# A change to a kernel

A Trainium2 kernel in raw Bass for eight cores. Each change is traced through the code before it is run; then its result is given, and at the end why.

## The inputs

From the reference program:

~~~python
D_MODEL = 2048
BATCH = 8
SEQ = 2048
DEPTH = 1
CHUNK = 64
Q_BLOCK = 128
EPS = 1e-6
MIX_WIDTH = D_MODEL
DA_HEADS = 8
DA_V_DIM = (MIX_WIDTH // 2) // DA_HEADS
DA_QK_DIM = DA_V_DIM // 2
DA_WIDTH = DA_HEADS * DA_V_DIM
DA_QK_WIDTH = DA_HEADS * 2 * DA_QK_DIM
ML_HEADS = 4
ML_HEAD_DIM = (MIX_WIDTH // 2) // ML_HEADS
ML_WIDTH = ML_HEADS * ML_HEAD_DIM
CONV_K = 4
D_FF = 4 * D_MODEL
PLE_DIM = 256
SPLIT_SIZES = (DA_QK_WIDTH, DA_QK_WIDTH, DA_WIDTH,
               ML_WIDTH, ML_WIDTH, ML_WIDTH, ML_WIDTH, ML_HEADS, ML_HEADS,
               D_MODEL, D_MODEL)
IN_COLS = sum(SPLIT_SIZES)
NEG_INF = -1e30
kernel_name = 'hybrid_diffattn_mlstm_block'
def setup_inputs(seed: int = 0) -> dict:
    key = jax.random.key(seed)
    ks = jax.random.split(key, 24)
    f32 = jnp.float32
    def nrm(k, shape, scale):
        return jax.random.normal(k, shape, f32) * scale
    def gain(k, shape):
        return 1.0 + 0.05 * jax.random.normal(k, shape, f32)
    return {
        'x': nrm(ks[0], (BATCH, SEQ, D_MODEL), 1.0),
        'p': nrm(ks[1], (DEPTH, BATCH, SEQ, PLE_DIM), 1.0),
        'g_mix': gain(ks[2], (DEPTH, D_MODEL)),
        'w_in': nrm(ks[3], (DEPTH, D_MODEL, IN_COLS), D_MODEL ** -0.5),
        'conv_w': nrm(ks[4], (DEPTH, CONV_K, 2 * ML_WIDTH), CONV_K ** -0.5),
        'conv_b': nrm(ks[5], (DEPTH, 2 * ML_WIDTH), 0.02),
        'b_i': nrm(ks[6], (DEPTH, ML_HEADS), 0.1) - 1.0,
        'b_f': nrm(ks[7], (DEPTH, ML_HEADS), 0.5) + 3.0,
        'lam_q1': nrm(ks[8], (DEPTH, DA_QK_DIM), 0.1),
        'lam_k1': nrm(ks[9], (DEPTH, DA_QK_DIM), 0.1),
        'lam_q2': nrm(ks[10], (DEPTH, DA_QK_DIM), 0.1),
        'lam_k2': nrm(ks[11], (DEPTH, DA_QK_DIM), 0.1),
        'da_sub_g': gain(ks[12], (DEPTH, DA_V_DIM)),
        'ml_norm_g': gain(ks[13], (DEPTH, ML_WIDTH)),
        'w_pa': nrm(ks[14], (DEPTH, DA_WIDTH, D_MODEL), DA_WIDTH ** -0.5),
        'w_pb': nrm(ks[15], (DEPTH, ML_WIDTH, D_MODEL), ML_WIDTH ** -0.5),
        'w_o': nrm(ks[16], (DEPTH, D_MODEL, D_MODEL), D_MODEL ** -0.5),
        'g_mlp': gain(ks[17], (DEPTH, D_MODEL)),
        'w_up': nrm(ks[18], (DEPTH, D_MODEL, D_FF), D_MODEL ** -0.5),
        'w_down': nrm(ks[19], (DEPTH, D_FF, D_MODEL), D_FF ** -0.5),
        'g_ple': gain(ks[20], (DEPTH, D_MODEL)),
        'w_ple_gate': nrm(ks[21], (DEPTH, D_MODEL, D_MODEL), D_MODEL ** -0.5),
        'w_ple_proj': nrm(ks[22], (DEPTH, PLE_DIM, D_MODEL), PLE_DIM ** -0.5),
        'g_final': gain(ks[23], (D_MODEL,)),
    }
~~~

## The kernel

This version passes the check below. Parts that the changes do not touch are left out, as marked.

~~~python
import math
from contextlib import ExitStack
import numpy as np
import concourse.bass as bass
import concourse.mybir as mybir
from concourse.bass_utils import run_bass_kernel_spmd
F32 = mybir.dt.float32
BF16 = mybir.dt.bfloat16
AF = mybir.ActivationFunctionType
ALU = mybir.AluOpType
AX = mybir.AxisListType
S = 2048
# ... lines 13 to 15 left out
LAMBDA_INIT = 0.8 - 0.6 * math.exp(0.0)
C_AQ, C_AK, C_AV, C_MQ, C_MK, C_MV, C_MO, C_MI, C_MF, C_GA, C_GB = (
# ... lines 18 to 23 stand in the diff
        self.handle = handle
        self.step = step
# ... lines 26 to 28 left out
    def next(self, key):
        self.n += self.step
        assert key not in self.seen, key
        self.seen[key] = self.n
        return self.handle, self.step
    def at(self, key):
        return self.handle, (self.step if self.values is None else self.values[key])
# ... lines 36 to 39 left out
        self.engine = engine
        self.past = {}
    def wait_ge(self, handle, value):
        if self.past.get(handle.name, 0) < value:
            self.past[handle.name] = value
            self.engine.wait_ge(handle, value)
class Counts:
# ... lines 47 to 51 left out
    def __call__(self, name, step=1):
        if name not in self.all:
            handle = self.es.enter_context(self.nc.semaphore(name))
            known = None if self.values is None else self.values.get(name, {})
            self.all[name] = Count(handle, step, known)
        return self.all[name]
    def dma(self, name):
        return self("d_" + name, 16)
    def table(self):
# ... lines 61 to 79 stand in the diff
    rows = []
    def add(key, name, idx):
# ... lines 82 to 88 stand in the diff
            add(("wo", half, b), "w_o", b)
    def mlp(half, c, what):
        for b in range(8):
            add((what, half, c, b), "w_" + what, 8 * c + b)
# ... lines 93 to 109 left out
def fill_groups(h):
    out = []
    if 0 < h < 7:
        out += [(("qk", h + 1, t, n), 3.5) for t in range(4) for n in range(2)]
# ... lines 114 to 129 stand in the diff
    quarters = [(g, q, c / 4) for g, c in groups for q in range(4)]
    out = {name: [] for name, _ in places}
    spent, at = 0.0, 0
    for name, upto in places:
        while at < len(quarters) and spent < total * upto - 1e-9:
            g, q, c = quarters[at]
            out[name].append((g, q))
            spent += c
            at += 1
    for g, q, _ in quarters[at:]:
        out[places[-1][0]].append((g, q))
    return out
def attention_steps():
    steps = []
    for s in range(NU + 3):
        h, i = divmod(s, 16)
        parts = []
# ... lines 147 to 159 left out
        parts.sort(key=lambda p: p[1])
# ... lines 161 to 163 left out
    fill = {}
    for h in range(8):
        places = []
        base = 0.0
        for i in range(16):
            s = 16 * h + i
            parts = steps[s]
# ... lines 171 to 176 left out
def mlstm_steps():
    fill = {}
    for h in range(3):
        places = []
        for c in range(16):
            u = 16 * h + c
# ... lines 183 to 188 stand in the diff
        self.nc = nc
        self.es = es
        self.C = Counts(nc, es, values)
        self.map()
        self.steps = attention_steps()
        self.ml_fill = mlstm_steps()
        self.rows = blocks_table()
        self.slot = {key: s for key, _, _, s, _ in self.rows}
        self.drows = dense_rows()
# ... lines 198 to 201 left out
    def map(self):
        nc = self.nc
        def din(name, shape):
            return nc.dram_tensor(name, list(shape), F32, kind="ExternalInput").ap()
# ... lines 206 to 215 left out
        self.in_lam = din("lam", (1, 256))
        self.in_subg = din("sub_g", (1, 128))
# ... lines 218 to 223 stand in the diff
        Y0 = H0 + 32768
        H1 = Y0 + 32768
        AT = H1 + 32768
        Y1 = AT
        M = Y1 + 32768
        STG = M + 32768
        WO = STG + 16384
        SM = WO + 32768
        T = self.tile
# ... lines 233 to 279 left out
        self.gT = T("gT", STG + 14336, [8, 512], F32)
        self.xs = [T(f"xs{i}", AT + 32768 * i, [128, KC, 512], F32) for i in range(2)]
        self.lamt = T("lamt", Y0, [128, 4, 64], F32)
        self.qT = [T(f"qT{b}", Y0 + 8192 * b, [128, S], BF16) for b in range(2)]
        self.kT = [T(f"kT{b}", Y0 + 8192 * b + 4096, [128, S], BF16) for b in range(2)]
# ... lines 285 to 291 stand in the diff
        self.oa = [T(f"oa{i}", AT + 45056 + 4096 * i, [128, 8, 128], F32) for i in range(2)]
        self.yT = T("yT", AT + 53248, [128, 8, 128], BF16)
        self.ys = [T(f"ys{i}", AT + 55296 + 2048 * i, [128, 1024], BF16) for i in range(2)]
        C0 = AT + 59392
        self.junk = T("junk", AT + 81408, [128, 128], BF16)
# ... lines 297 to 301 left out
        self.gaa = T("gaa", GW + 768, [128, 64], F32)
        self.gA2 = T("gA2", GW + 1024, [64, 2], F32)
# ... lines 304 to 309 stand in the diff
        self.mq = [T(f"mq{b}", Y0 + 8192 * b, [128, 2, S], BF16) for b in range(2)]
        self.mk = [T(f"mk{b}", Y0 + 16384 + 8192 * b, [128, 2, S], BF16) for b in range(2)]
        mo = [AT]
# ... lines 313 to 331 left out
        self.ya = [T("ya0", Y0, [128, 8, 1024], BF16), T("ya1", Y1, [128, 8, 1024], BF16)]
# ... lines 333 to 339 stand in the diff
        self.xo = [T(f"xo{i}", Y1 + 2048 * i, [128, 512], F32) for i in range(4)]
        self.sqacc = T("sqacc", WO + 24576, [128, 2, 512], F32)
        self.rstd = T("rstd", WO + 24576 + 4096, [128, 2, 512], F32)
        self.rt = [T(f"rt{i}", STG + 2048 * i, [128, 512], F32) for i in range(3)]
        self.sq2 = [T("sq20", STG + 6144, [128, 512], F32), T("sq21", STG + 14336, [128, 512], F32)]
# ... lines 345 to 347 left out
        self.pb = [self.es.enter_context(nc.psum_tensor(f"pb{i}", [128, 512], F32))[:, :] for i in range(8)]
# ... lines 349 to 359 left out
    def dview(self, key, a=16, b=256):
# ... lines 361 to 363 left out
        if a.values is not None and key in a.values:
            return a.at(key)
        return v.at(key) if v.values is None or key in v.values else a.at(key)
    def tables(self):
        self.gbank = {}
        ring, k = (0, 1, 2, 3, 6, 7), 0
        self.p0 = []
        for t in range(4):
            gs = [("qk", 0, t, 0), ("qk", 0, t, 1)] + [("v", 0, 4 * t + j) for j in range(4)]
# ... lines 373 to 378 left out
        for h in range(8):
            for g, _ in fill_groups(h):
                self.gbank[g] = 6 + k % 2
                k += 1
        for h in range(1, 4):
# ... lines 384 to 396 stand in the diff
                row = rest.pop(0)
                self.dslot[row[0]] = self.dslot[ev[1]]
                self.after[ev[1]] = row
        self.xlist = [g for g in groups if g[0] == "wo"] + [("h2b", kc, tt) for kc in range(KC) for tt in range(2)]
# ... lines 401 to 406 stand in the diff
        if key[0] == "wo":
            return self.C("dve_dtook").at(key)
        return self.C("dve_norm").at(("m1", key[1], 0) if key[2] == 0 else ("m1", key[1]))
    def dense_events(self):
        out = []
        side = []
        def run(n=1):
            for _ in range(n):
                if side:
                    ev = side.pop(0)
                    if ev:
                        out.append(ev)
# ... lines 419 to 422 left out
        def merge(half):
# ... lines 424 to 435 stand in the diff
                        run()
                out.append(("free", ("pab", half, ng)))
# ... lines 438 to 444 left out
        def up(half, c):
# ... lines 446 to 448 left out
        def pg(half):
# ... lines 450 to 489 left out
    def pe(self, e):
        C, pb, pbb = self.C, self.pb, self.pbb
        w = Waiter(e)
        group, score, wt, pv = C("pe_group"), C("pe_score"), C("pe_wt"), C("pe_pv")
# ... lines 494 to 498 left out
        def quarter(g, q, first=False):
            b = self.gbank[g]
            if q == 0:
                bank(b)
                blk = block_of(g)
                w.wait_ge(*C.dma(f"w{self.slot[blk]}").at(blk))
            wv = self.wview(block_of(g))
            for kc in range(4 * q, 4 * q + 4):
                if first:
                    t = g[2]
                    w.wait_ge(*(C("pool_h") if kc % 4 == 3 else C("dve_h")).at((t, kc)))
# ... lines 510 to 516 stand in the diff
                busy[b] = self.evac(g)
        def gate_tokens(t):
# ... lines 519 to 578 left out
        for s, parts in enumerate(self.steps):
# ... lines 580 to 689 left out
        for ev in self.events:
            if ev[0] == "stat":
                _, job, tt = ev
# ... lines 693 to 700 left out
            ts = slice(512 * tt, 512 * tt + 512)
            ns = slice(128 * (m % 2), 128 * (m % 2) + 128)
            b = self.dindex[g] % 6
            o = bank(b)
# ... lines 705 to 711 stand in the diff
                for kc in range(8):
                    w.wait_ge(*C.dma(f"ry0_{kc}" if half == 0 else "ry1_0").at(0))
                    i = e.matmul(o, lhsT=wv[:, kc, ns], rhs=self.ya[half][:, kc, ts], start=kc == 0, stop=kc == 7)
            if kind == "yb":
# ... lines 716 to 718 left out
            if kind == "wo":
                for kc in range(KC):
                    w.wait_ge(*C("dve_merged").at((half, kc, tt)))
# ... lines 722 to 740 left out
    def dblock(self, g):
        kind, half, m = g[0], g[1], g[-2]
        if kind in ("ya", "yb"):
            return ("pab", half, m // 2)
        if kind == "pp":
            return ("pp", half)
        if kind in ("up", "down"):
# ... lines 748 to 754 stand in the diff
        return self.C("pool_sum").at(last)
    def act(self, e):
        C, pb, pbb = self.C, self.pb, self.pbb
        w = Waiter(e)
        took = C("act_took_group")
        def square_x(t, j):
            w.wait_ge(*(C.dma(f"x{(t % 2) * 4 + j // 2}").at(t) if t else C.dma(f"xf{j}").at(0)))
            dst = self.nacc if j == 0 else self.nsq[j % 2]
# ... lines 763 to 768 left out
            e.activation(out=dst, in_=self.xs[t % 2][:, 2 * j:2 * j + 2, :], func=AF.Square).then_inc(*C("act_xsq").next((t, j)))
        def norm_x(t):
            for kc in range(3, 16, 4):
# ... lines 772 to 775 left out
                e.activation(out=x, in_=x, func=AF.Copy, scale=self.gmix[:, kc:kc + 1]).then_inc(*C("act_xs").next((t, kc)))
# ... lines 777 to 782 left out
            e.activation(out=self.nrs, in_=pb[5], func=AF.Ln, bias=self.cst[:, 0:1], scale=1.0 / D).then_inc(*C("act_ln").next(t))
            w.wait_ge(*C("act_ln").at(t))
            e.activation(out=self.nrs, in_=self.nrs, func=AF.Exp, scale=-0.5).then_inc(*C("act_nrs").next(t))
        def take(g):
            w.wait_ge(*C("pe_group").at(g))
            b = self.gbank[g]
            if g[0] == "qk":
                _, h, t, n = g
# ... lines 791 to 794 left out
                dst = (self.qT if n == 0 else self.kT)[h % 2]
                e.activation(out=dst[:, 512 * t:512 * t + 512], in_=pb[b], func=AF.Copy).then_inc(*took.next(g))
            if g[0] == "v":
                _, p, tb = g
                if p == 1 and tb >= 14:
                    w.wait_ge(*C("dve_gates").at("gaa"))
# ... lines 801 to 806 stand in the diff
            w.wait_ge(*C("dve_taps").at((h, kind, n, t)))
            j = 8 * kind + 4 * n + t
# ... lines 809 to 811 left out
            e.activation(out=self.thb, in_=self.acc[j % 2], func=AF.Tanh, scale=16.0 if kind == 0 else 1.0).then_inc(*C("act_thb").next((h, kind, n, t)))
        def conv_taken(g):
            _, h, kind, n, t = g
            j = 8 * kind + 4 * n + t
            if j:
# ... lines 817 to 822 stand in the diff
            if j >= 2:
                w.wait_ge(*C("dve_conv").at((h, (j - 2) // 8, (j - 2) // 4 % 2, (j - 2) % 4)))
            elif h:
                w.wait_ge(*C("dve_conv").at((h - 1, 1, 1, 3)))
            e.activation(out=acc, in_=raw[:, 3:515], func=AF.Identity, bias=self.convb[:, kcg:kcg + 1], scale=self.convw[:, kcg, 3:4]).then_inc(*C("act_acc").next((h, kind, n, t)))
# ... lines 828 to 855 left out
        def gate_step(k):
            gate = C("act_gates")
            if k == 0:
                w.wait_ge(*C("dve_gates").at("absf"))
                w.wait_ge(*C("pool_const").at("one"))
                e.activation(out=self.gab, in_=self.gab, func=AF.Exp, scale=-1.0).then_inc(*gate.next("gexpf"))
# ... lines 862 to 885 left out
        for s, parts in enumerate(self.steps):
# ... lines 887 to 890 left out
            for part, quarters in parts:
                if part[0] == "E":
# ... lines 893 to 902 left out
                    dst = self.e1[s % 3] if m == 0 else self.e2[s % 2]
# ... lines 904 to 944 left out
        def part_b(u):
# ... lines 946 to 956 left out
            e.activation(out=self.mjunk, in_=psN[:, 0:256], func=AF.Square, scale=self.dmr[u % 2][:, 1:2], accum_out=self.ssm[:, u:u + 1]).then_inc(*C("act_hsq").next(u))
        def part_c(u):
# ... lines 959 to 961 left out
            e.activation(out=self.hmb[u % 2], in_=pb[2 + u % 2][:, 0:256], func=AF.Copy, scale=self.dmr[u % 2][:, 4:5]).then_inc(*C("act_hm").next(u))
        def part_d(u):
            h, c = divmod(u, 16)
            w.wait_ge(*C("pe_yb").at(u))
            if u >= 8:
                w.wait_ge(*C.dma(f"yb{(u // 4) % 2}").at(u // 4 - 2))
            for n in range(2):
                e.activation(out=self.ybs[(u // 4) % 2][:, n, 128 * (c % 4):128 * (c % 4) + 128], in_=pbb[2 + u % 2][:, 128 * n:128 * n + 128],
                             func=AF.Copy, scale=self.mlgc[:, 2 * h + n:2 * h + n + 1]).then_inc(*C("act_yb").next((u, n)))
# ... lines 971 to 986 left out
        dtook, sqr = C("act_dtook"), C("act_dsq")
        ups = pgs = wos = 0
        for ev in self.events:
            if ev[0] == "stat":
                _, job, tt = ev
# ... lines 992 to 995 left out
                e.activation(out=self.rstd[:, tt, :], in_=pb[6 + tt], func=AF.Ln, bias=self.cst[:, 0:1], scale=1.0 / D).then_inc(*C("act_dln").next((job, tt)))
                w.wait_ge(*C("act_dln").at((job, tt)))
                e.activation(out=self.rstd[:, tt, :], in_=self.rstd[:, tt, :], func=AF.Exp, scale=-0.5).then_inc(*C("act_rstd").next((job, tt)))
            if ev[0] != "group":
                continue
            g = ev[1:]
# ... lines 1002 to 1015 stand in the diff
                    w.wait_ge(*C("dve_u").at(self.ulist[ups - 3]))
                else:
                    w.wait_ge(*C("pool_sum").at(("wo", 1, 15, 1)))
                if g == ("up", 1, 1, 0, 0):
                    w.wait_ge(*C("pe_dense").at(("pp", 0, 15, 1)))
                    w.wait_ge(*C("dve_res").at(("pp", 0, 15, 1)))
                e.activation(out=self.rt[ups % 3], in_=o, func=AF.Relu).then_inc(*dtook.next(g))
                ups += 1
            if kind == "pg":
                w.wait_ge(*C("pe_dense").at(g))
# ... lines 1026 to 1029 left out
                e.activation(out=self.tg[pgs % 2], in_=o, func=AF.Tanh, scale=0.5).then_inc(*dtook.next(g))
                pgs += 1
            if kind in ("wo", "pp") or (kind == "down" and g[2] == 3):
                k = self.sqindex[g]
                if kind == "wo":
                    src = self.R[:, m, ts] if half == 0 else self.xo[k % 4]
                    buf, back = self.sq[k % 4], 4
                    w.wait_ge(*C("dve_dtook").at(g))
                if kind == "down":
                    src, buf, back = self.R[:, m, ts], self.sq2[k % 2], 2
                    w.wait_ge(*C("dve_dtook").at(g))
# ... lines 1041 to 1048 left out
                elif m > 2 or (m == 2 and back < 4 and self.sqlist[k - back][-2]):
                    w.wait_ge(*C("pool_sum").at(self.sqlist[k - back]))
# ... lines 1051 to 1053 left out
    def dve(self, e):
        C, pb, pbb = self.C, self.pb, self.pbb
        w = Waiter(e)
        took = C("dve_took_group")
        def add_x(t, j):
# ... lines 1059 to 1061 left out
            e.tensor_tensor(out=self.nacc, in0=self.nacc, in1=self.nsq[j % 2], op=ALU.add).then_inc(*C("dve_nacc").next((t, j)))
# ... lines 1063 to 1071 left out
        def take(g):
            w.wait_ge(*C("pe_group").at(g))
            _, h, t, n = g
# ... lines 1075 to 1079 left out
        def conv_last(h, kind, n, t):
            j = 8 * kind + 4 * n + t
            w.wait_ge(*C("act_thb").at((h, kind, n, t)))
            dst = (self.mq if kind == 0 else self.mk)[h % 2]
            e.scalar_tensor_tensor(out=dst[:, n, 512 * t:512 * t + 512], in0=self.thb, scalar=1.0, in1=self.acc[j % 2], op0=ALU.add,
                                   op1=ALU.mult).then_inc(*C("dve_conv").next((h, kind, n, t)))
        def conv(g):
            _, h, kind, n, t = g
# ... lines 1088 to 1206 left out
        for s, parts in enumerate(self.steps):
# ... lines 1208 to 1247 left out
        def part_b(u):
            h, c = divmod(u, 16)
            idx = 4 * c + h
            if c < 15:
                for n in range(2):
# ... lines 1253 to 1257 left out
                    else:
                        w.wait_ge(*C("dve_state").at((u - 1, n)))
                        e.scalar_tensor_tensor(out=self.cst_[:, n, :], in0=self.cst_[:, n, :], scalar=self.Gd[:, idx:idx + 1], in1=pb[4 + n][:, 0:257],
                                               op0=ALU.mult, op1=ALU.add).then_inc(*C("dve_state").next((u, n)))
# ... lines 1262 to 1271 left out
        def part_c(u):
            w.wait_ge(*C("act_hm").at(u))
            if u >= 2:
                w.wait_ge(*C("pe_yb").at(u - 2))
            e.scalar_tensor_tensor(out=self.ybt[u % 2], in0=self.tho[u % 3], scalar=1.0, in1=self.hmb[u % 2], op0=ALU.add, op1=ALU.mult).then_inc(*C("dve_yb").next(u))
# ... lines 1277 to 1290 stand in the diff
        dtook = C("dve_dtook")
        ups = pgs = 0
        xn = 0
        for ev in self.events:
            if ev[0] == "apply":
                _, job, kc = ev
                w.wait_ge(*C("act_rstd").at((job, 1)))
                dst = self.merged if job[1] == "1" else self.hT[1]
                gn = self.gmlp if job[0] == "m" else self.gple
                if kc == 0 and job != "m0":
                    w.wait_ge(*C("pe_dense").at({"m1": ("wo", 1, 15, 1), "p0": ("down", 0, 3, 15, 1), "p1": ("up", 1, 3, 15, 1)}[job]))
# ... lines 1302 to 1314 left out
            if ev[0] == "final":
                _, half, kc = ev
# ... lines 1317 to 1322 left out
            if ev[0] != "group":
                continue
            g = ev[1:]
            kind, half, m, tt = g[0], g[1], g[-2], g[-1]
# ... lines 1327 to 1341 stand in the diff
                w.wait_ge(*C.dma(f"xs{k % 3}").at(k))
                if half == 0:
                    dst = self.R[:, m, ts]
                else:
                    q = self.sqindex[g]
                    dst = self.xo[q % 4]
# ... lines 1348 to 1350 left out
                e.scalar_tensor_tensor(out=dst, in0=o, scalar=0.5, in1=self.xst[k % 3], op0=ALU.mult, op1=ALU.add).then_inc(*dtook.next(g))
            if kind == "up":
                c = g[2]
                w.wait_ge(*C("act_dtook").at(g))
                if m == 0 and tt == 0:
# ... lines 1356 to 1358 left out
                    else:
                        prev = {(0, 1): ("down", 0, 0), (0, 2): ("down", 0, 1), (0, 3): ("down", 0, 2), (1, 0): ("down", 0, 3),
                                (1, 1): ("pg", 0), (1, 2): ("down", 1, 1), (1, 3): ("down", 1, 2)}[(half, c)]
                        w.wait_ge(*C("pe_dense").at(prev + (15, 1)))
                r = self.rt[ups % 3]
                ups += 1
                e.tensor_tensor(out=self.uT[half == 1 and c == 1][:, m, ts], in0=r, in1=r, op=ALU.mult).then_inc(*C("dve_u").next(g[1:]))
            if kind == "down":
                w.wait_ge(*C("pe_dense").at(g))
                if g[2]:
                    w.wait_ge(*dtook.at(("down", half, g[2] - 1, m, tt)))
# ... lines 1370 to 1372 left out
                e.tensor_tensor(out=r, in0=r, in1=o, op=ALU.add).then_inc(*dtook.next(g))
            if kind == "pp":
                tg = self.tg[pgs % 2]
                pgs += 1
                w.wait_ge(*C("act_dtook").at(("pg",) + g[1:]))
                w.wait_ge(*C("pe_dense").at(g))
                e.scalar_tensor_tensor(out=tg, in0=tg, scalar=1.0, in1=o, op0=ALU.add, op1=ALU.mult).then_inc(*dtook.next(g))
                w.wait_ge(*dtook.at(g))
                r = self.R[:, m, ts]
                e.scalar_tensor_tensor(out=r, in0=tg, scalar=0.5, in1=r, op0=ALU.mult, op1=ALU.add).then_inc(*C("dve_res").next(g))
    def pool(self, e):
        C = self.C
        w = Waiter(e)
        const = C("pool_const")
        def load(key, name, idx, slot, before):
            if before is not None:
                w.wait_ge(*before)
            src = self.W[name] if idx is None else self.W[name][idx]
            dst = self.wts[:, slot, :] if slot < 4 else self.wx[:, slot - 4, :]
            e.dma_start(out=dst, in_=src).then_inc(*C.dma(f"w{slot}").next(key))
        def used(key):
            if key.startswith("qk"):
                return C("pe_group").at(("qk", int(key[2:]), 3, 1))
            if key.startswith("vo"):
                return C("pe_vo").at(16 * int(key[2:]) + 15)
# ... lines 1398 to 1403 stand in the diff
            following.setdefault(before, []).append((key, name, idx, slot))
        def loads_after(key):
            for key2, name, idx, slot in following.get(key, ()):
                load(key2, name, idx, slot, used(key))
        def last_of(g):
            if g[0] == "qk" and g[2:] == (3, 1):
# ... lines 1410 to 1415 stand in the diff
        first = [r for r in self.rows if r[4] is None and r[3] < 4]
# ... lines 1417 to 1439 left out
        def load_first(i):
            key, name, idx, slot, _ = first[i]
# ... lines 1442 to 1451 left out
        for key in ("qk0", "v0", "qk1"):
            loads_after(key)
        for s, parts in enumerate(self.steps):
# ... lines 1455 to 1459 left out
            for part, quarters in parts:
                if part[0] == "P" and (s - 3) % 8 == 7:
                    t = s - 3
                    u8 = t // 8
# ... lines 1464 to 1467 left out
                    if u8 >= 2:
                        w.wait_ge(*C("pool_ts").at((u8 - 2, 7)))
                    e.tensor_scalar(out=rst, in0=ssq, scalar1=1.0 / 128.0, scalar2=EPS, op0=ALU.mult, op1=ALU.add).then_inc(*C("pool_r1").next(u8))
                    w.wait_ge(*C("pool_r1").at(u8))
                    e.tensor_tensor(out=rst, in0=rst, in1=self.mhalf, op=ALU.pow).then_inc(*C("pool_r2").next(u8))
                    e.memset(ssq, 0.0).then_inc(*C("pool_ssq").next(u8))
                    w.wait_ge(*C("pool_r2").at(u8))
                    for j in range(8):
                        e.tensor_scalar(out=self.oa[ob][:, j, :], in0=self.oa[ob][:, j, :], scalar1=rst[:, j:j + 1], scalar2=None,
                                        op0=ALU.mult).then_inc(*C("pool_ts").next((u8, j)))
                    if u8:
                        w.wait_ge(*C("pe_ya").at(u8 - 1))
                    w.wait_ge(*C("dve_small").at("lam"))
                    for j in range(8):
                        w.wait_ge(*C("pool_ts").at((u8, j)))
                        e.tensor_tensor(out=self.yT[:, j, :], in0=self.oa[ob][:, j, :], in1=self.subg, op=ALU.mult).then_inc(*C("pool_yt").next((u8, j)))
# ... lines 1484 to 1501 left out
        def part_b(u):
            dm = self.dmr[u % 2]
            w.wait_ge(*C("act_hsq").at(u))
            e.tensor_scalar(out=dm[:, 2:3], in0=self.ssm[:, u:u + 1], scalar1=1.0 / 256.0, scalar2=EPS, op0=ALU.mult, op1=ALU.add).then_inc(*C("pool_h2").next(u))
# ... lines 1506 to 1510 left out
        for key in ("mv1", "mo1"):
            row = [r for r in self.rows if r[0] == key][0]
            load(key, row[1], row[2], row[3], C("act_ya").at(15))
        part_a(0)
        for u in range(NM):
# ... lines 1516 to 1522 stand in the diff
                if name == "A" and u + 1 < NM:
                    part_a(u + 1)
                    if (u + 1) % 16 == 15:
# ... lines 1526 to 1536 stand in the diff
                key, name, idx = self.after[ev[1]]
                load(key, name, idx, self.dslot[key], C("pe_dense").at(self.lastgroup[ev[1]]))
# ... lines 1539 to 1546 left out
            if g in self.sqindex:
# ... lines 1548 to 1555 left out
                e.tensor_tensor(out=a, in0=a, in1=buf, op=ALU.add).then_inc(*total.next(g))
    def halo(self, e, w, g):
        C = self.C
        _, h, kind, n, t = g
# ... lines 1560 to 1567 left out
        else:
            prev = ("mq", h, (j - 1) // 8, (j - 1) // 4 % 2, (j - 1) % 4)
            w.wait_ge(*C("act_took_group").at(prev))
            e.tensor_copy(out=raw[:, 0:3], in_=old[:, 512:515]).then_inc(*C("pool_halo").next((h, kind, n, t)))
    def sp(self, e):
        C = self.C
# ... lines 1574 to 1593 left out
        e.dma_start(out=self.convb, in_=self.in_convb).then_inc(*C.dma("c4").next(0))
        e.dma_start(out=self.mlgc, in_=self.in_mlg).then_inc(*C.dma("c5").next(0))
# ... lines 1596 to 1610 stand in the diff
        w.wait_ge(*C("pool_hr").at(NM - 1))
        for b in range(2):
            w.wait_ge(*C.dma(f"yb{b}").at(14 + b))
        for h in range(8):
            e.dma_start(out=self.ya[0][:, h, :], in_=self.ya_s[0, :, h, :]).then_inc(*C.dma(f"ry0_{h}").next(0))
        for h in range(4):
            e.dma_start(out=self.yb[0][:, 2 * h:2 * h + 2, :], in_=self.yb_s[0, :, 2 * h:2 * h + 2, :]).then_inc(*C.dma(f"ry0_{8 + h}").next(0))
        e.dma_start(out=self.ya[1], in_=self.ya_s[1]).then_inc(*C.dma("ry1_0").next(0))
        e.dma_start(out=self.yb[1], in_=self.yb_s[1]).then_inc(*C.dma("ry1_1").next(0))
        def x_tile(key):
            k = self.xindex[key]
            if k >= 3:
                w.wait_ge(*self.xtaken(self.xlist[k - 3]))
            if key[0] == "wo":
# ... lines 1625 to 1631 stand in the diff
                q = 32 + 2 * m + tt
# ... lines 1633 to 1641 stand in the diff
                if self.xindex[g] + 2 < 64:
                    x_tile(self.xlist[self.xindex[g] + 2])
                if half == 1:
                    q = self.sqindex[g]
                    w.wait_ge(*C("dve_dtook").at(g))
# ... lines 1647 to 1650 left out
            if ev[0] == "final":
                _, half, kc = ev
# ... lines 1653 to 1730 left out
~~~

## The check

Each version is built for the chip and then run in the instruction-level simulator with its race detector on. The run must end, and the outputs must be finite and agree with the reference within bounds. A version can fail by a data race, a semaphore race, a deadlock, NaN or inf, wrong values, a read of memory that it has not written, or a refusal by the build. The simulator fills memory that was never written with NaN and refuses most reads of bytes that still belong to an earlier tile.

## Change 1, to the kernel above

~~~diff
--- before.py
+++ after.py
@@ -18,6 +18,7 @@
     0, 1024, 2048, 3072, 4096, 5120, 6144, 7168, 7172, 7176, 9224)
 NEG = -1.0e30
 NU = 128
+GATE_HEADS = (0, 1, 3, 5, 6)
 NM = 64
 class Count:
     def __init__(self, handle, step, values):
@@ -61,19 +62,19 @@
         return {name: c.seen for name, c in self.all.items()}
 def blocks_table():
     rows = [
-        ("qk0", "w_in", 0, 0, None), ("v0", "w_in", 8, 1, None), ("qk1", "w_in", 1, 2, None),
-        ("v1", "w_in", 9, 3, None),
-        ("qk2", "w_in", 2, 0, "qk0"), ("qk3", "w_in", 3, 1, "v0"), ("v2", "w_in", 10, 2, "qk1"),
-        ("qk4", "w_in", 4, 3, "v1"), ("qk5", "w_in", 5, 0, "qk2"), ("v3", "w_in", 11, 1, "qk3"),
-        ("qk6", "w_in", 6, 2, "v2"), ("qk7", "w_in", 7, 3, "qk4"),
-        ("mv0", "w_in", 20, 0, "qk5"), ("mo0", "w_in", 21, 1, "v3"),
-        ("mq0", "w_in", 12, 2, "qk6"), ("mk0", "w_in", 13, 3, "qk7"),
+        ("qk0", "w_in", 0, 0, None), ("v0", "w_in", 8, 1, None), ("qk1", "w_in", 1, 2, None), ("v1", "w_in", 9, 3, None),
+        ("g0", "w_in", 28, 0, "qk0"), ("qk2", "w_in", 2, 1, "v0"), ("g1", "w_in", 29, 2, "qk1"), ("qk3", "w_in", 3, 3, "v1"),
+        ("v2", "w_in", 10, 0, "g0"), ("qk4", "w_in", 4, 1, "qk2"), ("g2", "w_in", 30, 2, "g1"), ("qk5", "w_in", 5, 3, "qk3"),
+        ("v3", "w_in", 11, 0, "v2"), ("qk6", "w_in", 6, 1, "qk4"), ("g3", "w_in", 31, 2, "g2"), ("qk7", "w_in", 7, 3, "qk5"),
+        ("g4", "w_in", 32, 0, "v3"),
+        ("mo0", "w_in", 21, 1, "qk6"), ("mq0", "w_in", 12, 2, "g3"), ("mk0", "w_in", 13, 3, "qk7"), ("mv0", "w_in", 20, 0, "g4"),
         ("mq1", "w_in", 14, 2, "mq0"), ("mk1", "w_in", 15, 3, "mk0"),
         ("mv1", "w_in", 22, 4, None), ("mo1", "w_in", 23, 5, None),
         ("mq2", "w_in", 16, 2, "mq1"), ("mk2", "w_in", 17, 3, "mk1"),
         ("mv2", "w_in", 24, 0, "vo0"), ("mo2", "w_in", 25, 1, "vo0"),
         ("mq3", "w_in", 18, 2, "mq2"), ("mk3", "w_in", 19, 3, "mk2"),
         ("mv3", "w_in", 26, 4, "vo1"), ("mo3", "w_in", 27, 5, "vo1"),
+        ("g5", "w_in", 33, 2, "mq3"), ("g6", "w_in", 34, 3, "mk3"), ("g7", "w_in", 35, 2, "g5"),
     ]
     return rows
 def dense_rows():
@@ -82,7 +83,6 @@
         rows.append((key, name, idx))
     for half in range(2):
         for ng in range(8):
-            add(("ga", half, ng), "w_in", 28 + ng)
             add(("gb", half, ng), "w_in", 36 + ng)
             add(("pab", half, ng), "w_pab", ng)
         for b in range(8):
@@ -114,16 +114,20 @@
     if h in (0, 2, 4):
         p = h // 2 + 1
         out += [(("v", p, tb), 1.85) for tb in range(16)]
+    if h in GATE_HEADS:
+        out += gate_groups(GATE_HEADS.index(h))
     if h == 7:
         out += mq_groups(0)
     return out
+def gate_groups(blk):
+    return [(("g", blk, n, t), 3.5) for n in range(2) for t in range(4)]
 def mq_groups(h):
     return [(("mq", h, kind, n, t), 3.5) for kind in range(2) for n in range(2) for t in range(4)]
 def block_of(g):
     if g[0] == "qk":
         return f"qk{g[1]}"
-    if g[0] == "v":
-        return f"v{g[1]}"
+    if g[0] in ("v", "g"):
+        return f"{g[0]}{g[1]}"
     return f"mq{g[1]}" if g[2] == 0 else f"mk{g[1]}"
 def spread(groups, places):
     total = sum(c for _, c in groups)
@@ -183,6 +187,11 @@
             places.append(((u, "A"), min(1.0, (c + 0.4) / 13.0)))
             places.append(((u, "B"), min(1.0, (c + 1.0) / 13.0)))
         fill.update(spread(mq_groups(h + 1), places))
+    places = []
+    for c in range(16):
+        places.append(((48 + c, "A"), (c + 0.4) / 15.0))
+        places.append(((48 + c, "B"), (c + 1.0) / 15.0))
+    fill.update(spread([g for blk in range(len(GATE_HEADS), 8) for g in gate_groups(blk)], places))
     return fill
 class Kernel:
     def __init__(self, nc, es, values):
@@ -218,6 +227,7 @@
         self.out = nc.dram_tensor("out", [D, S], F32, kind="ExternalOutput").ap()
         self.ya_s = nc.dram_tensor("ya_s", [2, 128, 8, 1024], BF16).ap()
         self.yb_s = nc.dram_tensor("yb_s", [2, 128, 8, 1024], BF16).ap()
+        self.ga_s = nc.dram_tensor("ga_s", [16, 128, S], F32).ap()
         self.x1_s = nc.dram_tensor("x1_s", [16, 128, 1024], F32).ap()
         o = 8320
         H0 = o
@@ -285,7 +295,7 @@
         self.vv = [T(f"vv{b}", Y0 + 16384 + 8192 * b, [128, 16, 256], BF16) for b in range(2)]
         self.wgif = T("wgif", Y0 + 31744, [128, 16, 8], BF16)
         self.gtok = T("gtok", Y0 + 32256, [128, 16, 8], F32)
-        self.sb = [T(f"sb{i}", (AT, AT + 8192, AT + 69888)[i], [128, S], F32) for i in range(3)]
+        self.sb = [T(f"sb{i}", (AT, AT + 8192, AT + 70144)[i], [128, S], F32) for i in range(3)]
         self.e1 = [T(f"e1{i}", AT + 16384 + 4096 * i, [128, S], BF16) for i in range(3)]
         self.e2 = [T(f"e2{i}", AT + 28672 + 4096 * i, [128, S], BF16) for i in range(2)]
         self.wT = [T(f"wT{i}", AT + 36864 + 4096 * i, [128, 16, 128], BF16) for i in range(2)]
@@ -304,6 +314,7 @@
         self.grow = T("grow", GW + 1152, [1, 9, 64], F32)
         self.gmp = T("gmp", GW + 3584, [1, 68], F32)
         self.gms = T("gms", GW + 3968, [128, 2, 64], F32)
+        self.gst = [T(f"gst{i}", C0 + 4608 + 2048 * i, [128, 512], F32) for i in range(3)]
         self.raw = [T(f"raw{i}", C0 + 2176 * i, [128, 515], F32) for i in range(2)]
         self.acc = [T(f"acc{i}", C0 + 4352 + 2048 * i, [128, 512], F32) for i in range(2)]
         self.thb = T("thb", C0 + 8448, [128, 512], F32)
@@ -333,7 +344,7 @@
         self.yb = [T("yb0", Y0 + 16384, [128, 8, 1024], BF16), T("yb1", Y1 + 16384, [128, 8, 1024], BF16)]
         self.merged = T("merged", M, [128, KC, 1024], BF16)
         self.R = T("res", H0, [128, KC, 1024], F32)
-        self.tmpA = [T(f"tmpA{i}", STG + 2048 * i, [128, 512], F32) for i in range(2)]
+        self.tmpA = [T(f"tmpA{i}", STG + (0, 2048, 14336)[i], [128, 512], F32) for i in range(3)]
         self.tmpB = [T(f"tmpB{i}", STG + 4096 + 2048 * i, [128, 512], F32) for i in range(2)]
         self.xst = [T(f"xst{i}", STG + 8192 + 2048 * i, [128, 512], F32) for i in range(3)]
         self.sq = [T(f"sq{i}", STG + 2048 * i, [128, 512], F32) for i in range(4)]
@@ -384,13 +395,19 @@
             for g, _ in mq_groups(h):
                 self.gbank[g] = 6 + k % 2
                 k += 1
+        for blk in range(len(GATE_HEADS), 8):
+            for g, _ in gate_groups(blk):
+                self.gbank[g] = 6 + k % 2
+                k += 1
+        self.glist = [g for blk in range(8) for g, _ in gate_groups(blk)]
+        self.gindex = {g: k for k, g in enumerate(self.glist)}
         self.events = self.dense_events()
         groups = [ev[1:] for ev in self.events if ev[0] == "group"]
         self.dindex = {g: k for k, g in enumerate(groups)}
         self.lastgroup = {self.dblock(g): g for g in groups}
         self.dslot, self.after = {}, {}
         rest = list(self.drows)
-        for s in (2, 0, 1):
+        for s in (0, 1, 2):
             self.dslot[rest.pop(0)[0]] = s
         for ev in self.events:
             if ev[0] == "free" and rest:
@@ -401,6 +418,8 @@
         self.xindex = {key: k for k, key in enumerate(self.xlist)}
         self.sqlist = [g for g in groups if g[0] in ("wo", "pp") or (g[0] == "down" and g[2] == 3)]
         self.sqindex = {g: k for k, g in enumerate(self.sqlist)}
+        self.alist = [g for g in groups if g[0] == "ya"]
+        self.aindex = {g: k for k, g in enumerate(self.alist)}
         self.ulist = [g[1:] for g in groups if g[0] == "up"]
         self.pglist = [g for g in groups if g[0] == "pp"]
     def xtaken(self, key):
@@ -424,12 +443,11 @@
             for ng in range(8):
                 for n in range(2):
                     m = 2 * ng + n
-                    for what in ("ga", "gb"):
-                        for tt in range(2):
-                            out.append(("group", what, half, m, tt))
-                            run()
-                        if n == 1:
-                            out.append(("free", (what, half, ng)))
+                    for tt in range(2):
+                        out.append(("group", "gb", half, m, tt))
+                        run()
+                    if n == 1:
+                        out.append(("free", ("gb", half, ng)))
                     for tt in range(2):
                         out.append(("group", "ya", half, m, tt))
                         out.append(("group", "yb", half, m, tt))
@@ -510,7 +528,7 @@
                 if g[0] == "v":
                     i = e.matmul(pb[b][:, 0:256], lhsT=self.hblk(g[2], kc), rhs=wv[:, kc, :], start=kc == 0, stop=kc == 15)
                 else:
-                    n, t = (g[3], g[2]) if g[0] == "qk" else (g[3], g[4])
+                    n, t = {"qk": (g[-1], g[-2])}.get(g[0], (g[-2], g[-1]))
                     i = e.matmul(pb[b], lhsT=wv[:, kc, 128 * n:128 * n + 128], rhs=self.hs(t, kc), start=kc == 0, stop=kc == 15)
             if q == 3:
                 i.then_inc(*group.next(g))
@@ -705,7 +723,7 @@
             blk = self.dblock(g)
             w.wait_ge(*C.dma(f"w{self.dslot[blk]}").at(blk))
             wv = self.dview(blk)
-            if kind in ("ga", "gb"):
+            if kind == "gb":
                 for kc in range(KC):
                     i = e.matmul(o, lhsT=wv[:, kc, ns], rhs=self.hT[half][:, kc, ts], start=kc == 0, stop=kc == 15)
             if kind == "ya":
@@ -748,7 +766,7 @@
             return (kind, half, g[2], m // 2)
         return (kind, half, m // 2)
     def dtook(self, g):
-        return self.C("act_dtook" if g[0] in ("ga", "gb", "up", "pg") else "dve_dtook").at(g)
+        return self.C("act_dtook" if g[0] in ("gb", "up", "pg") else "dve_dtook").at(g)
     def sums(self, job, tt):
         last = {"m0": ("wo", 0, 15, tt), "m1": ("wo", 1, 15, tt), "p0": ("down", 0, 3, 15, tt),
                 "p1": ("down", 1, 3, 15, tt), "f0": ("pp", 0, 15, tt), "f1": ("pp", 1, 15, tt)}[job]
@@ -801,6 +819,11 @@
                 if p >= 2:
                     w.wait_ge(*C("pe_pv").at(16 * (2 * (p - 2) + 1) + 15))
                 e.activation(out=self.vv[p % 2][:, tb, :], in_=pb[b][:, 0:256], func=AF.Copy).then_inc(*took.next(g))
+            if g[0] == "g":
+                q = self.gindex[g]
+                if q >= 3:
+                    w.wait_ge(*C.dma(f"gs{q % 3}").at(q - 3))
+                e.activation(out=self.gst[q % 3], in_=pb[b], func=AF.Tanh, scale=0.5).then_inc(*took.next(g))
             if g[0] == "mq":
                 conv_taken(g)
         def conv_tanh(h, kind, n, t):
@@ -817,6 +840,9 @@
                 conv_tanh(h, (j - 1) // 8, (j - 1) // 4 % 2, (j - 1) % 4)
             raw, acc = self.raw[j % 2], self.acc[j % 2]
             kcg = kind * 8 + h * 2 + n
+            if h == 0 and j == 0:
+                for q in range(8 * len(GATE_HEADS) - 3, 8 * len(GATE_HEADS)):
+                    w.wait_ge(*C.dma(f"gs{q % 3}").at(q))
             w.wait_ge(*C("pool_halo").at((h, kind, n, t)))
             e.activation(out=raw[:, 3:515], in_=pb[self.gbank[g]], func=AF.Copy).then_inc(*took.next(g))
             w.wait_ge(*took.at(g))
@@ -1002,14 +1028,16 @@
             kind, half, m, tt = g[0], g[1], g[-2], g[-1]
             ts = slice(512 * tt, 512 * tt + 512)
             o = pb[self.dindex[g] % 6]
-            if kind in ("ga", "gb"):
+            if kind == "gb":
                 w.wait_ge(*C("pe_dense").at(g))
                 if m:
                     w.wait_ge(*C("dve_merged").at((half, m - 1, tt)))
                 elif half:
                     w.wait_ge(*C("pool_sum").at(("wo", 0, 15, 1)))
-                dst = (self.tmpA if kind == "ga" else self.tmpB)[tt]
-                e.activation(out=dst, in_=o, func=AF.Tanh, scale=0.5).then_inc(*dtook.next(g))
+                else:
+                    for q in range(61, 64):
+                        w.wait_ge(*C.dma(f"gs{q % 3}").at(q))
+                e.activation(out=self.tmpB[tt], in_=o, func=AF.Tanh, scale=0.5).then_inc(*dtook.next(g))
             if kind == "up":
                 w.wait_ge(*C("pe_dense").at(g))
                 if ups >= 3:
@@ -1277,14 +1305,14 @@
         part_a(0)
         for u in range(NM + 2):
             for g, q in self.ml_fill.get((u, "A"), ()):
-                if q == 3:
+                if q == 3 and g[0] == "mq":
                     conv(g)
             if u + 1 < NM:
                 part_a(u + 1)
             if 0 <= u - 1 < NM:
                 part_c(u - 1)
             for g, q in self.ml_fill.get((u, "B"), ()):
-                if q == 3:
+                if q == 3 and g[0] == "mq":
                     conv(g)
             if u < NM:
                 part_b(u)
@@ -1327,15 +1355,20 @@
             ts = slice(512 * tt, 512 * tt + 512)
             o = pb[self.dindex[g] % 6]
             if kind in ("ya", "yb"):
-                tmp = (self.tmpA if kind == "ya" else self.tmpB)[tt]
-                w.wait_ge(*C("act_dtook").at(("ga" if kind == "ya" else "gb", half, m, tt)))
+                a = self.aindex[("ya", half, m, tt)]
+                if kind == "ya":
+                    tmp = self.tmpA[a % 3]
+                    w.wait_ge(*C.dma(f"gl{a % 3}").at(a))
+                else:
+                    tmp = self.tmpB[tt]
+                    w.wait_ge(*C("act_dtook").at(("gb", half, m, tt)))
                 w.wait_ge(*C("pe_dense").at(g))
                 e.scalar_tensor_tensor(out=tmp, in0=tmp, scalar=1.0, in1=o, op0=ALU.add, op1=ALU.mult).then_inc(*dtook.next(g))
                 if kind == "yb":
                     w.wait_ge(*dtook.at(g))
                     if half and m == 0 and tt == 0:
                         w.wait_ge(*C("pe_dense").at(("wo", 0, 15, 1)))
-                    e.tensor_tensor(out=self.merged[:, m, ts], in0=self.tmpA[tt], in1=self.tmpB[tt], op=ALU.add).then_inc(*C("dve_merged").next((half, m, tt)))
+                    e.tensor_tensor(out=self.merged[:, m, ts], in0=self.tmpA[a % 3], in1=self.tmpB[tt], op=ALU.add).then_inc(*C("dve_merged").next((half, m, tt)))
             if kind == "wo":
                 k = self.xindex[g]
                 w.wait_ge(*C("pe_dense").at(g))
@@ -1398,6 +1431,8 @@
             if key.startswith("v"):
                 p = int(key[1:])
                 return C("pe_group").at(("v", p, 15))
+            if key.startswith("g"):
+                return C("pe_group").at(("g", int(key[1:]), 1, 3))
             return C("pe_group").at(("mq", int(key[2:]), 0 if key.startswith("mq") else 1, 1, 3))
         following = {}
         for key, name, idx, slot, before in self.rows:
@@ -1410,6 +1445,8 @@
                 return f"qk{g[1]}"
             if g[0] == "v" and g[2] == 15:
                 return f"v{g[1]}"
+            if g[0] == "g" and g[2:] == (1, 3):
+                return f"g{g[1]}"
             if g[0] == "mq" and g[3:] == (1, 3):
                 return ("mq" if g[2] == 0 else "mk") + str(g[1])
             return None
@@ -1516,7 +1553,7 @@
             h, c = divmod(u, 16)
             for name in ("A", "B"):
                 for g, q in self.ml_fill.get((u, name), ()):
-                    if q == 0:
+                    if q == 0 and g[0] == "mq":
                         self.halo(e, w, g)
                     if q == 3 and last_of(g):
                         loads_after(last_of(g))
@@ -1526,11 +1563,11 @@
                         loads_after(f"vo{(u + 1) // 16}")
             part_b(u)
             if u == 16 * 2 + 15:
-                k = self.drows[0]
-                load(k[0], k[1], k[2], 2, used("mq3"))
-                for j in (1, 2):
+                for j in range(2):
                     k = self.drows[j]
                     load(k[0], k[1], k[2], self.dslot[k[0]], used("vo2"))
+        k = self.drows[2]
+        load(k[0], k[1], k[2], self.dslot[k[0]], used("g7"))
         total = C("pool_sum")
         for ev in self.events:
             if ev[0] == "free" and ev[1] in self.after:
@@ -1596,15 +1633,35 @@
         e.dma_start(out=self.bif, in_=self.in_bif, allow_slow_non_contiguous=True).then_inc(*C.dma("c6").next(0))
         load_x(2)
         load_x(3)
-        for u8 in range(16):
+        def store_gate(g):
+            q = self.gindex[g]
+            _, blk, n, t = g
+            w.wait_ge(*C("act_took_group").at(g))
+            e.dma_start(out=self.ga_s[2 * blk + n, :, 512 * t:512 * t + 512], in_=self.gst[q % 3]).then_inc(*C.dma(f"gs{q % 3}").next(q))
+        def store_ya(u8):
             h, half = divmod(u8, 2)
             w.wait_ge(*C("act_ya").at(u8))
             e.dma_start(out=self.ya_s[half, :, h, :], in_=self.ys[u8 % 2]).then_inc(*C.dma(f"ya{u8 % 2}").next(u8))
-        for u4 in range(16):
+        def store_yb(u4):
             h, q = divmod(u4, 4)
             half, q4 = divmod(q, 2)
             w.wait_ge(*C("act_yb").at((4 * u4 + 3, 1)))
             e.dma_start(out=self.yb_s[half, :, 2 * h:2 * h + 2, 512 * q4:512 * q4 + 512], in_=self.ybs[u4 % 2]).then_inc(*C.dma(f"yb{u4 % 2}").next(u4))
+        for s, parts in enumerate(self.steps):
+            for part, quarters in parts:
+                if part[0] == "P" and s >= 15 and (s - 15) % 8 == 0:
+                    store_ya((s - 15) // 8)
+                for g, q in quarters:
+                    if q == 3 and g[0] == "g":
+                        store_gate(g)
+        store_ya(15)
+        for u in range(NM + 2):
+            for name in ("A", "B"):
+                for g, q in self.ml_fill.get((u, name), ()):
+                    if q == 3 and g[0] == "g":
+                        store_gate(g)
+                if name == "A" and u >= 2 and (u - 2) % 4 == 3:
+                    store_yb((u - 2) // 4)
         for b in range(2):
             w.wait_ge(*C.dma(f"ya{b}").at(14 + b))
         w.wait_ge(*C("pe_yb").at(NM - 1))
@@ -1625,7 +1682,7 @@
                 _, half, m, tt = key
                 t0 = 1024 * half + 512 * tt
                 if k == 0:
-                    w.wait_ge(*C("pe_dense").at(("ga", 0, 0, 0)))
+                    w.wait_ge(*C("pe_dense").at(("gb", 0, 0, 0)))
                 src = self.x[128 * m:128 * m + 128, t0:t0 + 512]
             else:
                 _, m, tt = key
@@ -1633,9 +1690,28 @@
                 w.wait_ge(*C.dma(f"xo{q % 4}").at(q))
                 src = self.x1_s[m, :, 512 * tt:512 * tt + 512]
             e.dma_start(out=self.xst[k % 3], in_=src).then_inc(*C.dma(f"xs{k % 3}").next(k))
-        x_tile(self.xlist[0])
-        x_tile(self.xlist[1])
+        def gate_tile(a):
+            _, half, m, tt = self.alist[a]
+            e.dma_start(out=self.tmpA[a % 3], in_=self.ga_s[m, :, 1024 * half + 512 * tt:1024 * half + 512 * tt + 512]).then_inc(*C.dma(f"gl{a % 3}").next(a))
+        for q in range(61, 64):
+            w.wait_ge(*C.dma(f"gs{q % 3}").at(q))
         for ev in self.events:
+            if ev[:2] == ("group", "ya"):
+                a = self.aindex[ev[1:]]
+                if a % 32 == 0:
+                    if a:
+                        w.wait_ge(*C("pool_sum").at(("wo", 0, 15, 1)))
+                    for j in range(3):
+                        gate_tile(a + j)
+                if a % 32 == 3 and a < 32:
+                    x_tile(self.xlist[0])
+                    x_tile(self.xlist[1])
+            if ev[:2] == ("group", "yb"):
+                _, half, m, tt = ev[1:]
+                a = self.aindex[("ya", half, m, tt)]
+                if a % 32 < 29:
+                    w.wait_ge(*C("dve_merged").at((half, m, tt)))
+                    gate_tile(a + 3)
             if ev[:2] == ("group", "wo"):
                 g = ev[1:]
                 _, half, m, tt = g
~~~

### Trace

1. The hunks, in order.
- `GATE_HEADS`; `blocks_table` gains `g0`..`g7` in weight slots 0, 2 and 3; `dense_rows` loses `ga`.
- `fill_groups`, `gate_groups` and `block_of`: gate groups during attention. `mlstm_steps`: blocks 5 to 7 at u = 48..63.
- New DRAM `ga_s`; tile `sb[2]` moves by 256 bytes; new tiles `gst0..2`; a third `tmpA` at STG+14336.
- `tables`: banks 6/7 for the late gates, `glist`/`gindex`, dense slots (0,1,2), `alist`/`aindex`.
- `dense_events`, PE: `ga` removed, new n/t unpacking. `dtook` follows.
- ACT: gate evacuation, a wait at conv j = 0, the first `gb` wait.
- DVE: conv guards, `gl` waits, `tmpA[a % 3]`.
- Pool: `used`, `last_of`, the dense preloads.
- SP: interleaved stores, `gate_tile` loads, later first x tiles.

2. Weight slots by hand. Slot 0 runs qk0, g0, v2, v3, g4, mv0, mv2. Slot 1 runs v0, qk2, qk4, qk6, mo0, mo2. Slot 2 runs qk1, g1, g2, g3, mq0..mq3, g5, g7. Slot 3 runs v1, qk3, qk5, qk7, mk0..mk3, g6. Use by head: h0 v1,g0; h1 qk2,g1; h2 qk3,v2; h3 qk4,g2; h4 qk5,v3; h5 qk6,g3; h6 qk7,g4; h7 mq0,mk0. Each predecessor is finished in an earlier head: g4 needs v3 (h4), mk0 needs qk7 (h6), mv0 needs g4 (h6). `used("gN")` waits on `("g", N, 1, 3)`, which is the last group since n is outer and t is inner. `last_of` matches the same `(1, 3)`. Every load waits for the old reader.

3. Does the dense stage still find its slots? `drows[0]` and `drows[1]` go to slots 0 and 1 under `used("vo2")`, whose mv2/mo2 are finished at unit 47. `drows[2]` goes to slot 2 after the loop under `used("g7")`, the last user of slot 2. PE waits `d_w{slot}` per block. Consistent.

4. PE indices. For `("qk",h,t,n)` the dict gives (n,t) = (g[-1],g[-2]); for `mq` and `g` it gives (g[-2],g[-1]). The output chunk is 2·blk+n at tokens 512t, which is what `store_gate` writes. Columns come from blocks 28..35, the old `ga` ones, so the product is unchanged. Bank parity continues across heads, and `busy[b] = self.evac(g)` guards reuse; `evac` is left out, and so are the callers of ACT's `take`.

5. Space for `gst`. C0 = AT+59392, so gst0..2 fill AT+64000 to AT+70144, and sb2 fills AT+70144 to AT+78336. The gate scratch ends at GW+4480; where GW stands is left out, though a GW equal to C0 would end at C0+4480, below C0+4608. `gT` begins at STG+14336 = AT+79872, above sb2. Whether a left-out tile sits at AT+78080..78336 cannot be seen.

6. Who else holds those bytes? `xs1` ends at AT+65536, and its chunk 15 covers gst0's start. PE waits `pool_h` for kc 15 in the first groups, and gate groups follow on PE, so ACT's first write comes after it. `acc` and `thb` lie at C0+4352..10496 and overlap gst. At h = 0, j = 0 ACT waits gs for q = 37, 38, 39, one per semaphore, before any acc or thb write; these are the last of 40 attention gates. `raw` ends at C0+4352, so Pool's halo touches no gst byte.

7. The reverse direction: may gate 40 overwrite acc or thb while DVE still reads it for head 3? Total cost is 84; the first place takes 0.4/15·84 = 2.24, three quarters of a group, and the second reaches 5.6, seven quarters. So gate 40 completes in (48,"B"). PE must by then have issued unit 48's scores, which need head 3's `mk`, the product of the last `dve_conv`. Those PE waits are left out, but the data demands them. No printed line opens a race here.

8. gst reuse and SP order. ACT at q ≥ 3 waits `gs{q%3}` at q-3. SP stores gates in ACT's order but also blocks on `store_ya`. Could that be circular? Batch 0 is stored at s = 15, while Pool normalises it at s = 10; ACT's `act_ya` place is left out. ACT can run three gates ahead, and a head has at most 8 gates over 16 steps, so a cycle needs a long delay past s = 15. The last in-loop call is s = 127, batch 14; batch 15 is stored after. For `store_yb`, u = 5 gives batch 0, whose last unit is 3, and u = 65 gives batch 15, unit 63, matching the two-unit lag of DVE's `part_c(u - 1)` and the PE step after it. All 16 are stored.

9. Reads of `ga_s`. SP waits gs for 61, 62, 63, covering residues 1, 2, 0. The earlier stores of each semaphore were forced complete by ACT's q-3 wait, so no partial counts mix; the Trainium skill warns that two DMAs sharing a semaphore can do so. All 64 gate pieces are written: 16 chunks × 4 token tiles.

10. `tmpA` loads. At a = 0 SP issues tiles 0, 1, 2. After `dve_merged` for a it issues a+3 into the same slot, last at a = 28 → 31. DVE waits `gl{a%3}` at a, then writes in place, waits `dtook` for yb, and reads `tmpA[a % 3]` and `tmpB[tt]`. The cumulative dtook count covers the ya write too. Slot refill follows the merge read. For half 1, a = 32, 33, 34 use slots 2, 0, 1, each emptied by a = 29, 30, 31.

11. What else uses the tmpA bytes? tmpA0/1 overlap `sq0/1`. Half 0's `wo` squares follow the merges, since PE waits every `dve_merged`. At a = 32 SP waits `pool_sum` of `("wo",0,15,1)`, so the squares are summed before the refill. tmpA2 is STG+14336..16384: above `xst` (ends STG+14336), shared with `sq21`, which is used only from the down groups on, after both merges. It ends exactly at WO. `tmpB0` starts at STG+4096, below gst's end at STG+4608; the first `gb` waits gs 61..63 for both tt.

12. Dense deadlock check. At a = 3 SP issues x tiles 0 and 1; the `gb` (0,0,0) they wait for is long past. The prefetch of tiles 32, 33 happens at wo events before a = 32. SP's `pool_sum` wait at a = 32 needs only wo work whose x tiles are already issued. DVE's ya waits on tiles that SP issued after earlier merges only. No cycle.

13. Removing `ga` halves the `run()` calls of that loop; side events drain later, never earlier, so `hT[1]` is not overwritten sooner. The rest of the drain is left out.

14. Operands: Tanh from PSUM to fp32 SBUF on ACT, and SBUF/DRAM DMAs from SP. All legal.

15. Weighing. No printed line yields a fault. The riskiest access is the gst/acc/thb sharing, closed by the wait on gs 37..39. What remains is the left-out tile addresses and `evac`. The forecast is a pass.

Verdict before the run: it passes the check (chance of passing: 75 in 100).

### Result

The version passed the check. It also gave the right result on a Trainium2 chip.

## Why change 1 passed

A near version failed with a data race:

~~~text
RaceCondition: Single-core race (core 0)
WRITE(tmpB0_162) without proper synchronization with prior op READ(gst2_122) that updates d_gs2 to 336, but this WRITE only waited on d_gs2 >= 320. The prior op is SDMA packets on HWDGE queue of SP (qSPDynamicHW) engines 0,1,2,3,4,5,6,7,8,9,10,11,12,13,14,15 (#120 on engine 0).
Prior Instruction I-40034 :  SP DMACopy out=[dt.float32@ga_s_set+3933184:[[2048, 128], [1, 512]]] in=[dt.float32@gst2_122_set:[[512, 128], [1, 512]]] queue=qSPDynamicHW mode=Copy oob_is_err=True cce_op=AluOpType.bypass single_packet=False ant_dge_precooked=True  update:S[d_gs2]+=16
[cut]
~~~

From that version to this one:

~~~diff
--- before.py
+++ after.py
@@ -1035,4 +1035,7 @@
                 elif half:
                     w.wait_ge(*C("pool_sum").at(("wo", 0, 15, 1)))
+                else:
+                    for q in range(61, 64):
+                        w.wait_ge(*C.dma(f"gs{q % 3}").at(q))
                 e.activation(out=self.tmpB[tt], in_=o, func=AF.Tanh, scale=0.5).then_inc(*dtook.next(g))
             if kind == "up":
~~~

The tightest place is the reuse of `gst2` by `tmpB0`. With C0 = AT+59392, `gst2` covers AT+68096 to AT+70144. STG is AT+65536, so `tmpB0` covers AT+69632 to AT+71680: 512 bytes are shared.

ACT writes `tmpB` at the first `gb` groups, while SP's last gate stores may still read `gst`. Store 62 is the 21st on gs2 (q = 2, 5, ..., 62), so it brings the semaphore to 336. The offset 3933184 is (2·7+1)·128·2048 + 1024, which is gate 62 (blk 7, n 1, t 2).

The near version lacked the `else` with `range(61, 64)`. ACT's highest wait on gs2 was then q-3 = 59 before gate 62, the 20th store: 320, exactly the message's number. The wait on `pe_dense` orders nothing against an SDMA read. SP's own wait on 61 to 63 protects the `tmpA` loads, but not ACT's first `gb` write. The rule comes from the message: where nothing else shows that the reading DMA has finished, an engine that writes must have waited, itself or through another engine's wait, for the count to which that DMA brings the semaphore. The writer's instruction is cut from the message; it is likely the `gb` activation at m = 0, tt = 0. The added loop waits for 62 on gs2 and supplies the 336.

The trace in hindsight. The forecast was right. Step 11 decided it: it found `tmpB0` beginning at STG+4096, below gst's end at STG+4608, and closed it with the gs 61..63 wait; the near run confirms that pair. Step 15 ranked the acc/thb sharing as riskier, which no run shows failing.

Step 13 is false in "halves the `run()` calls of that loop": with the printed `run()` after ya/yb, each m goes from six to four. Step 7 is false in "the data demands them": a head has 16 units of 128 tokens, so unit 48's scores need `mk` only for its first 128 tokens, and not the last `dve_conv`, which writes tokens 1536 to 2047. Step 2's "Each predecessor is finished in an earlier head" fails for g7: g5 and g7 both run in units 48 to 63, and the wait on `used("g5")` orders them. In step 6 `raw` ends at C0+4236 (2176 + 515·4), not C0+4352; its conclusion stands.

Steps 4, 5, 7, 8 and 13 rested partly on left-out lines (`evac`, GW, PE's waits on `mk`, `act_ya`, the side events). The pass settles those doubts for the checker.

To carry over. When a staging tile is drained by DMA and a later stage lays another tile over its bytes, compute the overlap and, where nothing else shows that the last store has finished reading, check that the engine that writes the new tile waits, itself or through another engine's wait, for the last store's full count on that slot's semaphore.
